# A change to a kernel

A Trainium2 kernel in Tile. Each change is traced through the code before it is run; then its result is given, and at the end why.

## The inputs

From the reference program:

~~~python
D_MODEL = 1024
BATCH = 1
SEQ = 256
DEPTH = 4
N_MIXERS = 4
N_S5_LAYERS = (DEPTH + 3) // 4
N_MLSTM_LAYERS = (DEPTH + 2) // 4
N_FOX_LAYERS = (DEPTH + 1) // 4
N_RWKV_LAYERS = DEPTH // 4
NORM_EPS = 1e-6
D_FF = 4 * D_MODEL
S5_GROUP_CH = 16
S5_GROUPS = D_MODEL // S5_GROUP_CH
S5_STATE = 64
S5_DT_MIN = 1e-3
S5_DT_MAX = 1e-1
M_HEADS = 8
M_V_DIM = D_MODEL // M_HEADS
M_QK_DIM = M_V_DIM // 2
M_CONV = 4
M_CHUNK = 64
M_NORM_EPS = 1e-6
ML_IN = 2 * M_HEADS * M_QK_DIM + 2 * M_HEADS * M_V_DIM + 2 * M_HEADS
F_HEAD_DIM = 64
F_HEADS = D_MODEL // F_HEAD_DIM
F_QBLOCK = 128
F_IN = 4 * F_HEADS * F_HEAD_DIM + F_HEADS
R_HEAD_DIM = 64
R_HEADS = D_MODEL // R_HEAD_DIM
R_DECAY_LORA = int(max(32, round(1.8 * D_MODEL ** 0.5 / 32) * 32))
R_AAA_LORA = int(max(32, round(1.8 * D_MODEL ** 0.5 / 32) * 32))
R_GATE_LORA = int(max(32, round(0.6 * D_MODEL ** 0.8 / 32) * 32))
R_LN_EPS = 64e-5
R_IN = 3 * D_MODEL + R_DECAY_LORA + R_AAA_LORA + R_GATE_LORA
~~~

The reference program's inputs, by name, type and shape:

~~~text
x: float32 [1, 256, 1024]
mlp_norm_g: float32 [4, 1024]
mlp_w_up: float32 [4, 1024, 4096]
mlp_w_down: float32 [4, 4096, 1024]
final_norm_g: float32 [1024]
s5_norm_g: float32 [1, 1024]
s5_a_re: float32 [1, 64, 64]
s5_a_im: float32 [1, 64, 64]
s5_log_dt: float32 [1, 64]
s5_b_re: float32 [1, 64, 64, 16]
s5_b_im: float32 [1, 64, 64, 16]
s5_c_re: float32 [1, 64, 16, 64]
s5_c_im: float32 [1, 64, 16, 64]
s5_d: float32 [1, 1024]
s5_w_glu: float32 [1, 1024, 2048]
s5_b_glu: float32 [1, 2048]
ml_norm_g: float32 [1, 1024]
ml_w_in: float32 [1, 1024, 3088]
ml_conv_w: float32 [1, 4, 1024]
ml_conv_b: float32 [1, 1024]
ml_b_i: float32 [1, 8]
ml_b_f: float32 [1, 8]
ml_head_g: float32 [1, 1024]
ml_w_out: float32 [1, 1024, 1024]
fox_norm_g: float32 [1, 1024]
fox_w_in: float32 [1, 1024, 4112]
fox_b_f: float32 [1, 16]
fox_w_out: float32 [1, 1024, 1024]
rw_norm_g: float32 [1, 1024]
rw_mu: float32 [1, 6, 1024]
rw_w_in: float32 [1, 1024, 3360]
rw_w0: float32 [1, 1024]
rw_w_up: float32 [1, 64, 1024]
rw_a0: float32 [1, 1024]
rw_a_up: float32 [1, 64, 1024]
rw_g_up: float32 [1, 160, 1024]
rw_k_k: float32 [1, 1024]
rw_k_a: float32 [1, 1024]
rw_r_k: float32 [1, 16, 64]
rw_ln_g: float32 [1, 1024]
rw_ln_b: float32 [1, 1024]
rw_w_out: float32 [1, 1024, 1024]
~~~

## The kernel

This version passes the check below. Parts that the changes do not touch are left out, as marked.

~~~python
from contextlib import ExitStack
import numpy as np
import concourse.bass as bass
import concourse.tile as tile
from concourse import mybir
F32 = mybir.dt.float32
F32R = mybir.dt.float32r
U8 = mybir.dt.uint8
AF = mybir.ActivationFunctionType
ALU = mybir.AluOpType
AX = mybir.AxisListType
PSUM = bass.MemoryType.PSUM
# ... lines 13 to 19 left out
        self.at = None
class Clock:
# ... lines 22 to 34 left out
    def box(a):
# ... lines 36 to 39 left out
        off, ps = a.bass_ap.offset, ap[0][0]
# ... lines 41 to 53 left out
        for w, xs in ((False, ins), (True, outs)):
# ... lines 55 to 137 left out
        ev.at = max(self.clock.mark, self.cur)
# ... lines 139 to 192 left out
class Trunk:
    def __init__(self, ctx, tc, i, o):
# ... lines 195 to 218 left out
        self.ident = self.const.tile([128, 128], F32, name="ident")
# ... lines 220 to 225 left out
    def ps(self, name="ps", tag=None):
        self.nps += 1
        return self.pp.tile([128, 512], F32, name=name, tag=tag or self.tags[self.nps % len(self.tags)])
# ... lines 229 to 246 left out
    def turn(self, out, in_, rows):
        ident = self.ident[rows, rows]
        if out.start_partition() == 0:
            self.nc.tensor.transpose(out, in_, ident)
        else:
            self.nc.tensor.matmul(out, in_, ident, start=True, stop=True)
# ... lines 253 to 258 left out
    def meansq(self):
# ... lines 260 to 265 left out
        ss = self.sm.tile([128, 2], F32, name="ss", tag="ss")
# ... lines 267 to 278 left out
    def turned(self, n, accs=False):
        ps = []
# ... lines 281 to 317 left out
        nc.scalar.copy(out=rb, in_=p[:, :T])
# ... lines 319 to 334 left out
    def lead(self, groups, xhl, out):
        nc = self.nc
        ps = [self.ps("pa") for _ in groups]
# ... lines 338 to 379 left out
    def resid(self, acc, tt, n, scale=None):
# ... lines 381 to 387 left out
    def tail(self, acc, last, scale=None, pool=None):
# ... lines 389 to 399 left out
        def add(tt, n):
# ... lines 401 to 453 left out
    def final(self):
# ... lines 455 to 458 left out
        for tt in range(2):
            for n in range(2):
                s = slice(n * 512, (n + 1) * 512)
# ... lines 462 to 468 left out
def s5(K):
    nc, i = K.nc, K.i
    od = Order(K, "s5")
    R = (slice(0, 64), slice(64, 128))
    with ExitStack() as st:
        P = lambda **k: st.enter_context(K.tc.tile_pool(**k))
        one = P(name="s51", bufs=1)
        dbl = P(name="s52", bufs=2)
        tt_, ts_, stt = nc.vector.tensor_tensor, nc.vector.tensor_scalar, nc.vector.scalar_tensor_tensor
        M, A, S = ALU.mult, ALU.add, ALU.subtract
# ... lines 479 to 487 left out
        braw = K.ev.tile([36, 512], F32, name="braw", tag="lo")
        nc.gpsimd.memset(braw, 0.0)
        for o in (0, 32):
            nc.sync.dma_start(out=braw[o:o + 4], in_=i["s5_b_glu"])
        bsel = K.ev.tile([36, 4, 128], F32, name="bsel", tag="lo")
        nc.sync.dma_start(out=bsel, in_=i["s5_bsel"])
        x4 = one.tile([128, 32, 64], F32, name="x4")
        nc.sync.dma_start(out=x4, in_=i["s5_x"])
        v = {}
        def new(n):
            v[n] = one.tile([128, 32], F32, name="v_" + n)
            return v[n]
        ar, ai = par[:, 0], par[:, 1]
        dt = new("dt")
        nc.scalar.activation(out=dt, in_=par[:, 2], func=AF.Exp)
        tt_(out=new("lr"), in0=dt, in1=ar, op=M)
        tt_(out=new("th"), in0=dt, in1=ai, op=M)
        nc.scalar.activation(out=new("mag"), in_=v["lr"], func=AF.Exp)
        nc.scalar.activation(out=new("mag4"), in_=v["lr"], func=AF.Exp, scale=4.0)
        big = 12582912.0
        ts_(out=new("k"), in0=v["th"], scalar1=float(0.5 / np.pi), scalar2=big, op0=M, op1=A)
        ts_(out=v["k"], in0=v["k"], scalar1=-big, scalar2=None, op0=A)
        r = v["th"]
        for c in (6.28125, 0.0019350051879882812, 3.019916050561733e-07):
            stt(out=r, in0=v["k"], scalar=-c, in1=r, op0=M, op1=A)
        ts_(out=r, in0=r, scalar1=3.1415925, scalar2=-3.1415925, op0=ALU.min, op1=ALU.max)
        nc.scalar.activation(out=new("ra"), in_=r, func=AF.Abs)
        ts_(out=v["ra"], in0=v["ra"], scalar1=-1.0, scalar2=float(np.pi / 2), op0=M, op1=A)
# ... lines 516 to 519 left out
        tt_(out=pw[:, 0, :, 0], in0=v["mag"], in1=v["cs"], op=M)
        tt_(out=pw[:, 1, :, 0], in0=v["mag"], in1=v["sn"], op=M)
        def tt_(out, in0, in1, op):
            for n in range(2 if len(out.shape) == 5 else 0):
                nc.vector.tensor_tensor(out=out[:, n], in0=in0[:, n], in1=in1[:, n], op=op)
            if len(out.shape) < 5:
                nc.vector.tensor_tensor(out=out, in0=in0, in1=in1, op=op)
        def cmul(o, a, b, t):
            tt_(out=o, in0=a[0], in1=b, op=M)
            tt_(out=t, in0=a[1], in1=b, op=M)
            tt_(out=o[:, 0], in0=o[:, 0], in1=t[:, 1], op=S)
            tt_(out=o[:, 1], in0=o[:, 1], in1=t[:, 0], op=A)
        ri = lambda f: (f(0), f(1))
        p1 = ri(lambda n: pw[:, n, :, 0])
        w2 = lambda a, n: a.unsqueeze(1).broadcast_to([128, 2, 32, n])
        cmul(pw[:, :, :, 1:2], ri(lambda n: w2(pw[:, n, :, 0:1], 1)), pw[:, :, :, 0:1], tmp[:, :, :, 0:1])
        cmul(pw[:, :, :, 2:], ri(lambda n: w2(pw[:, n, :, 1:2].broadcast_to([128, 32, 2]), 2)), pw[:, :, :, :2], tmp)
        tt_(out=new("inv"), in0=ar, in1=ar, op=M)
        tt_(out=new("i2"), in0=ai, in1=ai, op=M)
        tt_(out=v["inv"], in0=v["inv"], in1=v["i2"], op=A)
# ... lines 540 to 544 left out
        tt_(out=cr, in0=v["zr"], in1=ar, op=M)
        tt_(out=new("c2"), in0=p1[1], in1=ai, op=M)
        tt_(out=cr, in0=cr, in1=v["c2"], op=A)
        tt_(out=cr, in0=cr, in1=v["inv"], op=M)
        tt_(out=ci, in0=p1[1], in1=ar, op=M)
        tt_(out=v["c2"], in0=v["zr"], in1=ai, op=M)
        tt_(out=ci, in0=ci, in1=v["c2"], op=S)
        tt_(out=ci, in0=ci, in1=v["inv"], op=M)
        cmul(cp[:, :, :, 1:], ri(lambda n: w2(pw[:, n, :, :3], 3)), cp[:, :, :, 0:1].broadcast_to([128, 2, 32, 3]), ct)
        nc.gpsimd.tensor_tensor(out=dg[:, 0], in0=dg[:, 0], in1=dg[:, 1], op=M)
        rb = K.rstd_row(K.rstd())
        rm = K.ev.tile([128, 64, 4], F32, name="rm", tag="hi")
        rs = one.tile([128, 64], F32, name="rs")
# ... lines 558 to 568 left out
        bk = 1.5 * 2.0 ** 9
        ts_(out=ang, in0=r, scalar1=float(2 / np.pi), scalar2=None, op0=M)
        ts_(out=hi, in0=ang, scalar1=bk, scalar2=None, op0=A)
        ts_(out=hi, in0=hi, scalar1=-bk, scalar2=None, op0=A)
        for n, c in enumerate((6.28125, 0.0019350051879882812, 3.019916050561733e-07)):
            stt(out=lo, in0=hi, scalar=-c / 4, in1=lo if n else r, op0=M, op1=A)
        ts_(out=lo, in0=lo, scalar1=float(2 / np.pi), scalar2=None, op0=M)
# ... lines 576 to 579 left out
        Vv, win, wi, qq, ss_ = {}, {}, {}, {}, {}
        g3 = lambda a: a.unsqueeze(1).unsqueeze(4).broadcast_to(s4)
        b3 = lambda a: a.unsqueeze(3).broadcast_to(s4)
        evs = lambda: [Event() for _ in range(4)]
        kt_ev, in_ev, turn_ev, out_ev, scan_ev, y_ev, g_ev = [evs() for _ in range(7)]
        def turning(q):
            if q > 1:
                yield scan_ev[q - 2]
            gs = slice(8 * q, 8 * q + 8)
            f, turns = rot[:, 1, gs], rot[:, 0, gs]
            lon = dbl.tile([128, 8, 64], F32, name="lon", tag="lon", bufs=1)
            for g in range(8):
                at = lambda a: a[:, 8 * q + g:8 * q + g + 1]
                nc.scalar.activation(out=turns[:, g], in_=iota, func=AF.Copy, scale=at(hi))
                nc.scalar.activation(out=f[:, g], in_=iota, func=AF.Identity, scale=at(ang), bias=bigc)
                nc.scalar.activation(out=lon[:, g], in_=iota, func=AF.Copy, scale=at(lo))
            yield
            stt(out=f, in0=f, scalar=-big, in1=turns, op0=A, op1=S)
            tt_(out=f, in0=f, in1=lon, op=S)
# ... lines 599 to 602 left out
            nc.scalar.activation(out=c, in_=c, func=AF.Sin, scale=float(-2 * np.pi), bias=qpi)
            nc.scalar.activation(out=f, in_=f, func=AF.Sin, scale=float(-2 * np.pi))
            od.fire(turn_ev[q])
        def inmap(q):
            if q > 1:
                yield kt_ev[q - 2]
            gs = slice(8 * q, 8 * q + 8)
            e = dbl.tile(s4, F32, name="E", tag="E")
            cbd = cbds[q % 2]
            for g2 in range(2):
                nc.scalar.copy(out=cbd[R[g2], 0, :, g2], in_=bc[R[g2], 2, gs])
                nc.scalar.mul(cbd[R[g2], 1, :, g2], bc[R[g2], 3, gs], -1.0)
            skip = dbl.tile([64, 8, 2, 16], F32, name="skip", tag="skip")
            nc.gpsimd.tensor_tensor(out=skip, in0=dg[:, 0, gs].unsqueeze(3).broadcast_to([64, 8, 2, 16]),
                                    in1=hmask[:64].unsqueeze(1).unsqueeze(1).broadcast_to([64, 8, 2, 16]), op=M)
            t = dbl.tile(s4, F32, name="t4", tag="t4", bufs=1)
            bg = dbl.tile([128, 2, 8, 16], F32, name="bg", tag="bg", bufs=1)
            tt_(out=bg, in0=bc[:, :2, gs], in1=bc[:, 4, gs].unsqueeze(1).broadcast_to([128, 2, 8, 16]), op=M)
            cmul(e, ri(lambda n: g3(cp[:, n, gs])), b3(bg), t)
            yield
# ... lines 623 to 634 stand in the diff
                yield scan_ev[q - 2]
            qq[q] = dbl.tile([128, 2, 8, 64], F32, name="qq", tag="qq")
            for n in range(2):
# ... lines 638 to 644 stand in the diff
                yield
            pk = K.ps("kt")[:64, :256].rearrange("p (g a h) -> p g a h", g=8, a=2)
            for g in range(8):
                for n in range(2):
                    nc.tensor.matmul(pk[:, g].rearrange("p a h -> p (a h)"), flat(e[:, n, g]),
                                     cbd[:, n, g].rearrange("p a h -> p (a h)"), start=(g + n == 0), stop=False)
# ... lines 651 to 658 stand in the diff
                yield y_ev[q - 2]
            p = K.ps("wi").rearrange("p (j g h) -> p j g h", j=4, g=8)
            for j in range(4):
                nc.tensor.matmul(p[:, j].rearrange("p g h -> p (g h)"), sel[:, j], kt.rearrange("p g h -> p (g h)"),
                                 start=True, stop=True)
            wi[q] = dbl.tile([128, 8, 4, 16], F32, name="wi", tag="wi")
            nc.scalar.copy(out=wi[q], in_=p.rearrange("p j g h -> p g j h"))
        def outmap(q):
            if q > 1:
                yield y_ev[q - 2]
            gs = slice(8 * q, 8 * q + 8)
            o = Vv[q] = Vb[:, q % 2]
            t = dbl.tile(s4, F32, name="t4", tag="t4", bufs=1)
            tt_(out=o, in0=g3(pw[:, 0, gs]), in1=b3(bc[:, 2:4, gs]), op=M)
            tt_(out=t, in0=g3(pw[:, 1, gs]), in1=b3(bc[:, 2:4, gs]), op=M)
            tt_(out=o[:, 0], in0=o[:, 0], in1=t[:, 1], op=S)
            stt(out=o[:, 1], in0=o[:, 1], scalar=-1.0, in1=t[:, 0], op0=M, op1=S)
        def scan(q):
            yield in_ev[q]
            yield turn_ev[q]
            if q > 1:
                yield y_ev[q - 2]
            gs = slice(8 * q, 8 * q + 8)
            c, s = rot[:, 0, gs], rot[:, 1, gs]
            dec = dbl.tile([128, 8, 64], F32, name="dec", tag="dec")
            nc.scalar.copy(out=dec, in_=v["mag4"][:, gs].unsqueeze(2).broadcast_to([128, 8, 64]))
            nc.gpsimd.memset(dec[:, :, 0:1], 0.0)
            w = dbl.tile([128, 2, 8, 64], F32, name="w", tag="w", bufs=1)
            t = dbl.tile([128, 2, 8, 64], F32, name="t", tag="t", bufs=1)
            c2, s2 = [a.unsqueeze(1).broadcast_to([128, 2, 8, 64]) for a in (c, s)]
            tt_(out=w, in0=qq[q], in1=c2, op=M)
            tt_(out=t, in0=qq[q], in1=s2, op=M)
            tt_(out=w[:, 0], in0=w[:, 0], in1=t[:, 1], op=A)
            tt_(out=w[:, 1], in0=w[:, 1], in1=t[:, 0], op=S)
            yield
            f = lambda a: a.rearrange("p g n -> p (g n)")
            for n in range(2):
                nc.vector.tensor_tensor_scan(out=f(t[:, n]), data0=f(dec), data1=f(w[:, n]), initial=0.0, op0=M, op1=A)
            ss = ss_[q] = dbl.tile([128, 2, 8, 65], F32, name="ss", tag="ss")
            nc.gpsimd.memset(ss[:, :, :, 0:1], 0.0)
            yield
            cmul(ss[:, :, :, 1:], (c2, s2), t, w)
            od.fire(scan_ev[q])
        def outputs(q):
            yield scan_ev[q]
            yield outs[q]
            yield ins[q]
            ss = ss_[q]
            p = K.ps("y").rearrange("p (g n) -> p g n", g=8)
# ... lines 708 to 714 stand in the diff
            y = K.ev.tile([128, 8, 64], F32, name="y", tag="r")
            nc.scalar.activation(out=y, in_=p, func=AF.Gelu_apprx_tanh)
            bounce = K.dram.tile([128, 512], F32, name=f"s5_y{q}")
            nc.scalar.dma_start(out=bounce, in_=y.rearrange("p g n -> p (g n)"))
            ym = K.ev.tile([128, 2, 4, 64], F32, name="ym", tag="hi")
            nc.scalar.dma_start(out=ym.rearrange("p a j n -> p (a j) n"),
                                in_=bounce.rearrange("(a h) (g n) -> (h g) a n", h=16, n=64))
            yield
            for n in range(2):
                k = 2 * q + n
                nat = ym[:, n].rearrange("p j n -> p n j")
                nc.scalar.copy(out=gx[:, k].rearrange("p (n j) -> p n j", j=4), in_=nat)
                nc.scalar.copy(out=ghl[:, k, 0], in_=gx[:, k])
            yield
            for n in range(2):
                k = 2 * q + n
                tt_(out=ghl[:, k, 1], in0=gx[:, k], in1=ghl[:, k, 0].bitcast(F32), op=S)
            od.fire(g_ev[q])
        def bias(acc, r):
# ... lines 734 to 736 left out
        def gated(acc, r, tt):
            fs = slice(r * 512, (r + 1) * 512)
            z = K.ev.tile([128, 512], F32, name="z2", tag="s")
            z1 = K.ev.tile([128, 512], F32, name="z1", tag="r")
            nc.scalar.activation(out=z, in_=acc[2 * tt + 1], func=AF.Tanh, scale=0.5)
            stt(out=z1, in0=z, scalar=1.0, in1=acc[2 * tt], op0=A, op1=M)
            stt(out=K.h[tt][:, fs], in0=z1, scalar=0.5, in1=K.h[tt][:, fs], op0=M, op1=A)
        acc0, acc1 = K.accs(), []
        def glu0():
            yield bias_ev
            bias(acc0, 0)
# ... lines 748 to 761 left out
        def glu1():
            for ev in y_ev:
                yield ev
            acc1.extend([K.pp.tile([128, 512], F32, name=f"g{n}", tag=("ps", "pa")[n % 2]) for n in range(4)])
            bias(acc1, 1)
# ... lines 767 to 769 left out
        def pre():
            nc.scalar.copy(out=two_, in_=bsel)
            nc.scalar.copy(out=bhl, in_=braw)
            tt_(out=bhl[32:36], in0=braw[32:36], in1=bhl[32:36].bitcast(F32), op=S)
        tt_(out=rm, in0=rb.rearrange("p (n s) -> p n s", s=4), in1=smask.unsqueeze(1).broadcast_to([128, 64, 4]), op=M)
# ... lines 775 to 815 left out
def fox(K):
    nc, i = K.nc, K.i
    od = Order(K, "fox")
    with ExitStack() as st:
        P = lambda **k: st.enter_context(K.tc.tile_pool(**k))
        one = P(name="fx1", bufs=1)
        dbl = P(name="fx2", bufs=2)
# ... lines 823 to 828 left out
        bias = [one.tile([128, 16, 128], F32, name="bias0"), one.tile([128, 16, T], F32, name="bias1")]
# ... lines 830 to 835 left out
        def gates(pf):
# ... lines 837 to 865 left out
        def v_evac(k, p):
            nc.scalar.activation(out=v[:, k // 2, (k % 2) * 512:(k % 2 + 1) * 512], in_=p, func=AF.Identity,
                                 scale=rh[:, k // 2:k // 2 + 1])
        def attend(qk, pair, j):
# ... lines 870 to 880 left out
            for e_ in range(2):
# ... lines 882 to 885 left out
                rs = dbl.tile([128, 2], F32, name="rs", tag="rs", bufs=4)
                for tt in range(2):
                    o, n = 128 * tt, 128 * (tt + 1)
                    nc.vector.tensor_tensor_reduce(out=p[:, o:o + n], in0=sc[e_][:, o:o + n], in1=bias[tt][:, hd, :n],
                                                   scale=1.0, scalar=-3.0e38, op0=ALU.add, op1=ALU.max,
# ... lines 891 to 976 left out
        K.tail(acc, last, pool=P(name="fx3", bufs=2))
def mlstm(K):
    nc, i = K.nc, K.i
    od = Order(K, "mlstm")
    V = VEC
    with ExitStack() as st:
        P = lambda **k: st.enter_context(K.tc.tile_pool(**k))
        one = P(name="ml1", bufs=1)
        dbl = P(name="ml2", bufs=2)
# ... lines 986 to 1005 left out
        def gates(pf):
# ... lines 1007 to 1042 left out
        def conv(b, p):
# ... lines 1044 to 1048 left out
            for j in range(2):
                ft = 2 * b + j
                w = lambda n: K.vecs[:, cw + n * KT + ft:cw + n * KT + ft + 1]
                nc.scalar.activation(out=a[:, j], in_=zp[:, j, :T], func=AF.Identity, scale=w(0),
                                     bias=K.vecs[:, cb + ft:cb + ft + 1])
# ... lines 1054 to 1084 left out
        def outp(b):
# ... lines 1086 to 1090 left out
            yn = dbl.tile([128, 2, 2, 128], F32, name="yn", tag="yn")
# ... lines 1092 to 1113 left out
            py = K.ps("py")
# ... lines 1115 to 1165 left out
        K.tail(acc, last, pool=P(name="ml3", bufs=2))
def rwkv(K):
    nc, i = K.nc, K.i
    od = Order(K, "rwkv")
    V = VEC
    SHAPE4 = [128, 4, 4, 64]
    R = (slice(0, 64), slice(64, 128))
    with ExitStack() as st:
        P = lambda **k: st.enter_context(K.tc.tile_pool(**k))
        one = P(name="rw1", bufs=1)
        dbl = P(name="rw2", bufs=2)
        col = lambda n, c: K.vecs[:, V[n] + c:V[n] + c + 1]
# ... lines 1178 to 1214 left out
        bk, bkT = [None] * 4, [None] * 4
        prod, bv = [None] * 4, [None] * 4
        sv = one.tile([128, 2, 2, 4, 4, 64], F32, name="sv")
# ... lines 1218 to 1224 left out
        yn, rbm, Yt = [None] * 2, [None] * 2, [None] * 2
# ... lines 1226 to 1228 left out
        bank = lambda n, k: K.pacc.tile([128, 512], F32, name=n, tag=f"acc{k}")
        u3 = lambda t: t.rearrange("p a c t -> p (a c) t")
        def k_part(b, xk):
            hf, ps0 = b // 2, slice(2 * (b % 2), 2 * (b % 2) + 2)
            bk[b] = one.tile([128, 2, 4, 2, 64], F32, name="bk", tag="bk", bufs=5)
            t4 = lambda n, **k: K.ev.tile([128, 2, 4, 64], F32, name=n, **k)
            flat = lambda t: t.rearrange("p a c t -> p (a c t)")
# ... lines 1236 to 1242 left out
            for j in range(2):
                js = slice(j * T, (j + 1) * T)
# ... lines 1245 to 1248 left out
            for j in range(2):
                js = slice(j * T, (j + 1) * T)
# ... lines 1251 to 1262 left out
            pk = out[0]
            pk4 = pk.rearrange("p (a c t) -> p a c t", a=2, c=4)
            kr = t4("kr", tag="lo")
            for j in range(2):
                nc.scalar.activation(out=flat(kr)[:, j * T:(j + 1) * T], in_=pk[:, j * T:(j + 1) * T], func=AF.Identity,
                                     scale=col("rw_k_k", 2 * b + j))
# ... lines 1269 to 1271 left out
            for j in range(2):
                nc.scalar.activation(out=km[:, j], in_=tha[:, j], func=AF.Identity, scale=dcol(16, 2 * b + j),
                                     bias=dcol(24, 2 * b + j))
            nc.vector.tensor_tensor(out=km, in0=km, in1=pk4, op=ALU.mult)
            for e in range(2):
                nc.vector.tensor_tensor(out=bk[b][R[e], :, :, 1 - e], in0=km[R[e]], in1=E2[R[e]], op=ALU.mult)
            tmp["km", b] = km
            def rest():
                yield WAIT
                pn = K.ps("pn", "ps")
                nc.tensor.matmul(pn, bones, flat(sq), start=True, stop=True)
                rn = t4("rn", tag="s")
                nc.vector.tensor_scalar(out=flat(rn), in0=pn, scalar1=1e-24, scalar2=None, op0=ALU.max)
                nc.scalar.activation(out=rn, in_=rn, func=AF.Ln)
                nc.scalar.activation(out=rn, in_=rn, func=AF.Exp, scale=-0.5)
                yield WAIT
                nc.vector.tensor_tensor(out=kr, in0=kr, in1=rn, op=ALU.mult)
                nc.vector.scalar_tensor_tensor(out=tha, in0=tha, scalar=1.0, in1=kr, op0=ALU.add, op1=ALU.mult)
                for e in range(2):
                    nc.vector.scalar_tensor_tensor(out=X[hf][R[e], e, ps0, :, :64], in0=kr[R[e]], scalar=-1.0,
                                                   in1=E1[R[e], :, :, :64], op0=ALU.mult, op1=ALU.mult)
                    nc.vector.scalar_tensor_tensor(out=bk[b][R[e], :, :, e], in0=tha[R[e]], scalar=0.5, in1=E2[R[e]],
# ... lines 1294 to 1297 left out
        def r_part(b, xr):
            hf, ps0 = b // 2, slice(2 * (b % 2), 2 * (b % 2) + 2)
# ... lines 1300 to 1303 left out
            for e in range(2):
                nc.vector.tensor_tensor(out=X[hf][R[e], e, ps0, :, 64:], in0=pr[R[e]], in1=E1[R[e], :, :, 1:], op=ALU.mult)
            prod[b] = km
            for j in range(2):
                nc.vector.scalar_tensor_tensor(out=prod[b][:, j], in0=pr[:, j], scalar=col("rw_r_k", 2 * b + j), in1=km[:, j],
# ... lines 1309 to 1311 left out
        def v_part(b, xv):
            hf, p0 = b // 2, 2 * (b % 2)
            out = []
            yield from K.projN(two(i["rw_v"], b), xv, out)
            vt = K.ev.tile([128, 2, 4, 64], F32, name="vt", tag="s")
            nc.scalar.copy(out=vt.rearrange("p a c t -> p (a c t)"), in_=out[0])
            def rest():
# ... lines 1319 to 1331 stand in the diff
                od.fire(v_ev[b])
                yield GO
            od.spawn(f"v{b}", rest())
        def inner(hf):
            yield ready[hf]
            for ev in kks[2 * hf:2 * hf + 2]:
# ... lines 1338 to 1341 left out
            for p in range(4):
                ms = [bank(f"m{hf}", 2 * (p % 2) + e).rearrange("p (c t) -> p c t", c=4) for e in range(2)]
                for c in range(4):
                    for e in range(2):
                        nc.tensor.matmul(ms[e][:, c], bk[2 * hf + p // 2][R[e], p % 2, c].rearrange("p a t -> p (a t)"),
                                         x[R[e], e, p, c], start=True, stop=True)
                for e in range(2):
                    m = ms[e]
                    kr, br = R[1 - e], R[e]
                    nc.scalar.copy(out=ar[br, p], in_=m[br, :, :64])
                    nc.vector.tensor_tensor(out=x[kr, e, p], in0=m[kr], in1=mask[kr].unsqueeze(1).broadcast_to([64, 4, 128]),
                                            op=ALU.mult)
                    nc.scalar.copy(out=rb_[br, p], in_=m[br, :, 64:])
                yield WAIT if p % 2 else GO
            for e in range(2):
                nc.gpsimd.affine_select(out=u3(rb_)[R[e]], in_=u3(rb_)[R[e]], pattern=[[0, 16], [1, 64]],
# ... lines 1358 to 1361 left out
            for q in range(4):
# ... lines 1363 to 1365 left out
                else:
                    nc.vector.scalar_tensor_tensor(out=cp, in0=src, scalar=m, in1=cp, op0=ALU.mult, op1=ALU.add)
            ad = K.dram.tile([16, 8, 16, 16], F32, name=f"rw_a{hf}")
            yield WAIT
            nc.scalar.dma_start(out=ad.rearrange("s d u t -> d s (u t)"), in_=cp.rearrange("p u t -> p (u t)"))
            blk = one.tile([128, 16, 16], F32, name="blk")
            yield WAIT
# ... lines 1373 to 1385 stand in the diff
            pd = one.tile([128, 16, 16], F32, name="pd", tag="pd")
            nc.gpsimd.memset(yx, 0.0)
            nc.gpsimd.memset(yx.rearrange("p c m t -> p (c m t)")[:, ::33], 1.0)
            yield WAIT
            for t in range(1, 16):
                nc.vector.tensor_tensor(out=pd[:, :t, :t], in0=yb[:, :t, :t],
                                        in1=blk[:, :t, t].unsqueeze(1).broadcast_to([128, t, t]), op=ALU.mult)
                nc.vector.tensor_reduce(out=yb[:, :t, t], in_=pd[:, :t, :t], axis=AX.X, op=ALU.add)
# ... lines 1394 to 1403 left out
            for g in range(2):
                aus.append(dbl.tile([128, 8, 64], F32, name="au", tag="zs", bufs=3))
                nc.vector.tensor_tensor(out=aus[g], in0=u3(ar)[:, 8 * g:8 * g + 8],
                                        in1=mask_a.unsqueeze(1).broadcast_to([128, 8, 64]), op=ALU.mult)
# ... lines 1408 to 1411 left out
            nc.vector.tensor_tensor(out=Xu.rearrange("p u (q t) -> p u q t", q=4),
                                    in0=cmp[:, :, 1].unsqueeze(2).broadcast_to([128, 16, 4, 16]),
                                    in1=mask_d.unsqueeze(1).unsqueeze(3).broadcast_to([128, 16, 4, 16]), op=ALU.mult)
            for q in range(4):
                nc.scalar.activation(out=Yu[:, :, 16 * q:16 * q + 16], in_=cmp[:, :, 0], func=AF.Copy,
                                     scale=mask_d[:, q:q + 1])
            yield WAIT
            for g in range(2):
                us = slice(8 * g, 8 * g + 8)
                au = aus[g]
                z = bank(f"z{hf}", 2 * hf).rearrange("p (u t) -> p u t", u=8)
                for u in range(8):
                    for e in range(2):
                        nc.tensor.matmul(z[R[e], u], au[R[e], u], Xu[R[e], 8 * g + u], start=True, stop=True)
                zs = dbl.tile([128, 8, 64], F32, name="zs", tag="zs", bufs=3)
                nc.scalar.copy(out=zs, in_=z)
                yield WAIT
                dx_ = bank(f"dx{hf}", 2 * hf + 1).rearrange("p (u t) -> p u t", u=8)
                dy = bank(f"dy{hf}", 2 * hf).rearrange("p (u t) -> p u t", u=8)
                for u in range(8):
                    for e in range(2):
                        nc.tensor.matmul(dx_[R[e], u], Yu[R[e], 8 * g + u], zs[R[e], u], start=True, stop=True)
                for u in range(8):
                    for e in range(2):
                        nc.tensor.matmul(dy[R[e], u], zs[R[e], u], Yu[R[e], 8 * g + u], start=True, stop=True)
                nc.vector.tensor_tensor(out=Xu[:, us], in0=Xu[:, us], in1=dx_, op=ALU.add)
                nc.vector.tensor_tensor(out=Yu[:, us], in0=Yu[:, us], in1=dy, op=ALU.add)
                yield GO
            yield WAIT
            z = bank(f"z2{hf}", 2 * hf).rearrange("p (u t) -> p u t", u=16)
# ... lines 1442 to 1462 left out
        def over():
# ... lines 1464 to 1470 left out
            for c in range(4):
# ... lines 1472 to 1484 left out
                nc.scalar.copy(out=s8(0, c), in_=b8(b3[R[0]]))
                nc.vector.tensor_copy(out=s8(1, c), in_=b8(b3[R[1]]))
                yield WAIT
                if c < 3:
                    b4 = bk8("b4", 0)
                    for hf, p, e in pairs:
                        nc.tensor.matmul(b4[R[e], 4 * hf + p], bkT[2 * hf + p // 2][:, e, p % 2, c], sv[:, hf, e, p, c], start=True, stop=True)
                    eb = eL[:, :, c].unsqueeze(2).broadcast_to([128, 8, 64])
                    sn = K.ev.tile([128, 8, 64], F32, name="sc", tag="s")
                    src = b4
                    if sc is not None:
                        nc.vector.tensor_tensor(out=sc, in0=sc, in1=b4, op=ALU.add)
                        src = sc
                    for e in range(2):
                        nc.vector.tensor_tensor(out=s8(e, c + 1), in0=b8(src[R[e]]), in1=b8(eb[R[e]]), op=ALU.mult)
# ... lines 1500 to 1502 left out
                for hf, p, e in pairs:
                    nc.tensor.matmul(b2[R[e], 4 * hf + p], rbm[hf][R[e], p, c], sv[R[e], hf, e, p, c], start=False, stop=(hf * 4 + p == 7))
                od.spawn(f"n{c}", norm(c, b2))
                yield WAIT
        def norm(c, b2):
# ... lines 1508 to 1512 left out
            rs = dbl.tile([128, 8], F32, name="rs", tag="rs")
            nb = dbl.tile([128, 8], F32, name="nb", tag="nb")
            nc.vector.tensor_scalar(out=rs, in0=mv[:, :, 1], scalar1=64e-5, scalar2=None, op0=ALU.add)
            K.rsqrt(rs, rs)
            yield WAIT
            nc.vector.scalar_tensor_tensor(out=nb, in0=mv[:, :, 0], scalar=-1.0, in1=rs, op0=ALU.mult, op1=ALU.mult)
            for p in range(8):
                nc.scalar.activation(out=yn[p // 4][:, p % 4, c], in_=b2[:, p], func=AF.Identity, scale=rs[:, p:p + 1],
                                     bias=nb[:, p:p + 1])
# ... lines 1522 to 1524 left out
        gates = [None] * 4
        def gate():
            yield g_ev
            gup = [one.tile([128, D], F32, name="gup", tag="bk", bufs=5) for _ in range(2)]
# ... lines 1529 to 1531 left out
            for b in range(4):
                pg = K.ps("pg", "ps")
                for j in range(2):
                    fs = slice((2 * b + j) * 128, (2 * b + j + 1) * 128)
                    nc.tensor.matmul(pg[:, j * T:(j + 1) * T], gup[0][:, fs], sg[0], start=True, stop=False)
                    nc.tensor.matmul(pg[:, j * T:(j + 1) * T], gup[1][:32, fs], sg[1], start=False, stop=True)
                gates[b] = xm[:, b // 2, 4 * (b % 2):4 * (b % 2) + 2]
                nc.scalar.copy(out=gates[b], in_=pg.rearrange("p (a t) -> p a t", a=2))
                yield GO
        def outp(b):
            hf = b // 2
            yield y_ev
# ... lines 1544 to 1561 stand in the diff
            yield WAIT
            if not acc:
                acc.extend(K.accs())
            if b < 3:
                yield from K.down(acc, two(i["rw_out"], b), hi, lo, b == 0, False)
            else:
                last.extend((two(i["rw_out"], b), hi, lo))
        def main():
# ... lines 1570 to 1572 left out
            nc.scalar.activation(out=tw[R[0]], in_=out[0][R[0], :T], func=AF.Tanh)
# ... lines 1574 to 1576 left out
            nc.scalar.copy(out=tw[R[1]], in_=out[0][R[0], :T])
# ... lines 1578 to 1591 left out
            for n, t in enumerate(sg):
                rows = t.shape[0]
                nc.scalar.activation(out=t, in_=out[0][:rows, n * T:(n + 1) * T], func=AF.Tanh, scale=0.5)
                nc.vector.tensor_scalar(out=t, in0=t, scalar1=0.5, scalar2=0.5, op0=ALU.mult, op1=ALU.add)
            od.fire(g_ev)
        od.spawn("m", main(), 2)
        for hf in range(2):
# ... lines 1599 to 1608 left out
for _n, _c in (("mlp_norm_g", 32), ("fox_norm_g", 8), ("fox_b_f", 1),
               ("ml_norm_g", 8), ("ml_conv_w", 32), ("ml_conv_b", 8), ("ml_b_if", 1), ("ml_head_g", 8),
               ("rw_norm_g", 8), ("rw_mu", 48), ("rw_w0", 8), ("rw_a0", 8), ("rw_k_a", 8), ("rw_k_k", 8), ("rw_r_k", 8),
               ("rw_ln_g", 8), ("rw_ln_b", 8)):
# ... lines 1613 to 1615 left out
def _pk(a):
    a = np.asarray(a)
    a = a.reshape(-1, a.shape[-1] // 128, 128)
    return a.transpose(2, 0, 1).reshape(128, -1)
def _col(a):
    c = np.zeros((128, 1), np.float32)
    c[:a.size, 0] = np.asarray(a).ravel()
    return c
def _layA(w):
    w = np.asarray(w)
# ... lines 1626 to 1629 left out
    return np.ascontiguousarray(w.reshape(KT, 128, n, 128).transpose(2, 1, 0, 3).reshape(n, 128, D))
def _layB(w):
    return np.ascontiguousarray(np.asarray(w).reshape(-1, 128, D))
def layout(inp):
    a = {}
    a["x"] = np.ascontiguousarray(np.asarray(inp["x"]).reshape(2, 128, D))
    a["ident"] = np.eye(128, dtype=np.float32)
    a["mlp_up"] = np.stack([_layA(w) for w in np.asarray(inp["mlp_w_up"])])
    a["mlp_dn"] = np.stack([_layB(w) for w in np.asarray(inp["mlp_w_down"])])
    a["final_g"] = np.ascontiguousarray(inp["final_norm_g"])
    w = np.asarray(inp["fox_w_in"])[0]
# ... lines 1641 to 1644 left out
    a["fox_out"] = _layB(np.asarray(inp["fox_w_out"])[0])
    w = np.asarray(inp["ml_w_in"])[0]
# ... lines 1647 to 1651 left out
    a["ml_out"] = _layB(np.asarray(inp["ml_w_out"])[0])
    bif = np.zeros(128, np.float32)
    bif[:8], bif[32:40] = np.asarray(inp["ml_b_i"])[0], np.asarray(inp["ml_b_f"])[0]
    cols = {"ml_norm_g": _pk(inp["ml_norm_g"]), "ml_conv_w": _pk(np.asarray(inp["ml_conv_w"])[0]),
            "ml_conv_b": _pk(inp["ml_conv_b"]), "ml_b_if": bif[:, None], "ml_head_g": _pk(inp["ml_head_g"])}
    w = np.asarray(inp["rw_w_in"])[0]
# ... lines 1658 to 1660 left out
    nw, na = np.asarray(inp["rw_w_up"]).shape[1], np.asarray(inp["rw_a_up"]).shape[1]
    a["rw_wl"], a["rw_al"] = _layA(w[:, c0:c0 + nw])[0], _layA(w[:, c0 + nw:c0 + nw + na])[0]
    a["rw_gl"] = _layA(w[:, c0 + nw + na:])
    a["rw_up"] = np.concatenate([np.asarray(inp["rw_w_up"])[0], np.asarray(inp["rw_a_up"])[0]], 0)
    a["rw_g_up"] = np.ascontiguousarray(np.asarray(inp["rw_g_up"])[0])
    a["rw_out"] = _layB(np.asarray(inp["rw_w_out"])[0])
    s, t = np.arange(128)[:, None] % 64, np.arange(64)[None, :]
    ma = (s // 32 == t // 32) & (s % 32 < 16) & (t % 32 >= 16)
    bo = np.arange(128)[:, None] // 64 == np.arange(128)[None, :] // 64
    md = s // 16 == np.arange(4)[None, :]
    a["rw_cst"] = np.concatenate([s < t, s <= t, ma, bo, md], 1).astype(np.float32)
    for n in ("norm_g", "mu", "w0", "a0", "k_a", "k_k", "ln_g", "ln_b"):
# ... lines 1673 to 1680 stand in the diff
    gph = lambda t: pair(t).transpose(1, 2, 0, 3).reshape(128, 32, 16)
    ng = np.repeat(np.asarray(inp["s5_norm_g"])[0].reshape(64, 1, 16), 64, 1)
    a["s5_bc"] = np.stack([gph(np.asarray(inp["s5_b_re"])[0]), gph(np.asarray(inp["s5_b_im"])[0]),
                           gph(np.asarray(inp["s5_c_re"])[0].transpose(0, 2, 1)),
                           gph(np.asarray(inp["s5_c_im"])[0].transpose(0, 2, 1)), gph(ng)], 1)
    dg = np.zeros((2, 4, 16, 64), np.float32)
    for n, t in enumerate(("s5_d", "s5_norm_g")):
        dg[n, 0] = np.asarray(inp[t])[0].reshape(64, 16).T
    a["s5_dg"] = np.ascontiguousarray(dg.reshape(2, 64, 32, 2).transpose(1, 0, 2, 3))
    g2, s, hh = [v.ravel() for v in np.meshgrid(np.arange(2), np.arange(4), np.arange(16), indexing="ij")]
    same = (g2[:, None] == g2) & (hh[:, None] == hh)
    sel = [same & (s[:, None] == j - 3 + s) for j in range(4)]
    a["s5_cst"] = np.concatenate(sel + [s[:, None] == 3 - np.arange(4), hh[:, None] == np.arange(16),
                                          np.broadcast_to(np.arange(64), (128, 64))], 1).astype(np.float32)
    a["s5_b_glu"] = np.ascontiguousarray(np.asarray(inp["s5_b_glu"])[0].reshape(4, 512))
    a["s5_bsel"] = np.repeat(1.0 * (np.arange(36)[:, None] % 32 == np.arange(4))[:, :, None], 128, 2).astype(np.float32)
    w = np.asarray(inp["s5_w_glu"])[0].reshape(4, 8, 2, 16, 2 * D).transpose(0, 2, 3, 1, 4).reshape(KT, 128, 2, 2, 512)
    a["s5_w_glu"] = np.ascontiguousarray(w.transpose(3, 0, 1, 2, 4).reshape(2, KT, 128, D))
    cols |= {"mlp_norm_g": _pk(inp["mlp_norm_g"]), "fox_norm_g": _pk(inp["fox_norm_g"]), "fox_b_f": _col(inp["fox_b_f"])}
# ... lines 1700 to 1724 left out
        K = Trunk(ctx, tc, i, o)
        for s, after in zip(stages, stages[1:] + [None]):
# ... lines 1727 to 1731 left out
def kernel(**inputs):
# ... lines 1733 to 1736 left out
    for name, a in layout(inputs).items():
        a = np.ascontiguousarray(a)
# ... lines 1739 to 1745 left out
~~~

## The check

Each version is built for the chip and then run in the instruction-level simulator with its race detector on. The run must end, and the outputs must be finite and agree with the reference within bounds. A version can fail by a data race, a semaphore race, a deadlock, NaN or inf, wrong values, a read of memory that it has not written, or a refusal by the build. The simulator fills memory that was never written with NaN and refuses most reads of bytes that still belong to an earlier tile. Tile gives a tile its slot at its first write; tiles of one tag take their slots in the order in which the code first writes them, while other ready work may be reordered; a deadlock over slots is found when the kernel is built.

## Change 1, to the kernel above

~~~diff
--- before.py
+++ after.py
@@ -623,12 +623,11 @@
             tt_(out=x4[:, gs], in0=x4[:, gs], in1=rs.unsqueeze(1).broadcast_to([128, 8, 64]), op=M)
             yield
             flat = lambda a: a.rearrange("p s h -> p (s h)")
-            w = win[q] = dbl.tile([128, 2, 8, 64], F32, name="win", tag="win")
+            w = win[q] = dbl.tile([128, 2, 4, 128], F32, name="win", tag="win")
             for n in range(2):
-                p = K.ps("et").rearrange("p (g s) -> p g s", g=8)
-                for g in range(8):
-                    for g2 in range(2):
-                        K.turn(p[R[g2], g], flat(e[R[g2], n, g]), R[g2])
+                p = K.ps("et").rearrange("p (m c) -> p m c", m=4)
+                for m in range(4):
+                    nc.tensor.transpose(p[:, m], e[:, n, 2 * m:2 * m + 2].rearrange("p g s h -> p (g s h)"), K.ident)
                 nc.scalar.copy(out=w[:, n], in_=p)
                 yield
             if q > 1:
@@ -638,7 +637,8 @@
                 p = K.ps("q").rearrange("p (g n) -> p g n", g=8)
                 for g in range(8):
                     for g2 in range(2):
-                        nc.tensor.matmul(p[R[g2], g], win[q][R[g2], n, g], x4[R[g2], 8 * q + g], start=True, stop=True)
+                        nc.tensor.matmul(p[R[g2], g], win[q][R[g % 2], n, g // 2, R[g2]], x4[R[g % 2], 8 * q + g // 2 * 2 + g2],
+                                         start=True, stop=True)
                 nc.scalar.copy(out=qq[q][:, n], in_=p)
                 if n:
                     od.fire(in_ev[q])
@@ -651,8 +651,9 @@
             nc.tensor.matmul(pk.rearrange("p g a h -> p (g a h)"), K.ident[:64, :64], skip.rearrange("p g a h -> p (g a h)"),
                              start=False, stop=True)
             kt = dbl.tile([128, 8, 16], F32, name="kt", tag="kt")
-            for g2 in range(2):
-                nc.scalar.copy(out=kt[R[g2]], in_=pk[:, :, g2])
+            for a in range(2):
+                nc.scalar.copy(out=kt[R[a]].rearrange("p (m b) h -> p m b h", b=2),
+                               in_=pk.rearrange("p (m a) b h -> p m a b h", a=2)[:, :, a])
             od.fire(kt_ev[q])
             yield
             if q > 1:
@@ -708,7 +709,7 @@
             for g in range(8):
                 for n in range(3):
                     for g2 in range(2):
-                        a, b = (Vv[q][R[g2], n, g], ss[R[g2], n, g, :64]) if n < 2 else (wi[q][R[g2], g], x4[R[g2], 8 * q + g])
+                        a, b = (Vv[q][R[g2], n, g], ss[R[g2], n, g, :64]) if n < 2 else (wi[q][R[g % 2], g // 2 * 2 + g2], x4[R[g % 2], 8 * q + g // 2 * 2 + g2])
                         nc.tensor.matmul(p[R[g2], g], a.rearrange("p j h -> p (j h)"), b, start=(n == 0), stop=(n == 2))
             od.fire(y_ev[q])
             yield
@@ -1319,13 +1320,15 @@
                 yield WAIT
                 pb = K.ps("pb", "ps")
                 nc.tensor.matmul(pb, bones, prod[b].rearrange("p a c t -> p (a c t)"), start=True, stop=True)
-                pv = K.ps("pv", "ps").rearrange("p (a c t) -> p a c t", a=2, c=4)
+                pv = K.ps("pv", "ps").rearrange("p (a d e t) -> p a d e t", a=2, d=2, e=2)
                 for a in range(2):
-                    for c in range(4):
-                        for e in range(2):
-                            K.turn(pv[R[1 - e], a, c], vt[R[e], a, c], R[e])
+                    for d in range(2):
+                        nc.tensor.transpose(pv[:, a, d].rearrange("p e t -> p (e t)"),
+                                            vt[:, a, 2 * d:2 * d + 2].rearrange("p c t -> p (c t)"), K.ident)
                 for e in range(2):
-                    nc.scalar.copy(out=sv[R[1 - e], hf, e, p0:p0 + 2], in_=pv[R[1 - e]])
+                    for f in range(2):
+                        nc.scalar.copy(out=sv[R[1 - e], hf, e, p0:p0 + 2].rearrange("p a (d f) t -> p a d f t", f=2)[:, :, :, f],
+                                       in_=pv[R[f], :, :, e])
                 bv[b] = prod[b].rearrange("p a c t -> p a (c t)")
                 nc.vector.tensor_tensor(out=prod[b].rearrange("p a c t -> p (a c t)"), in0=pb,
                                         in1=vt.rearrange("p a c t -> p (a c t)"), op=ALU.mult)
@@ -1373,13 +1376,12 @@
             nc.scalar.dma_start(out=blk, in_=ad.rearrange("s d u t -> (d u) s t"))
             for b in (2 * hf, 2 * hf + 1):
                 bkT[b] = one.tile([128, 2, 2, 4, 64], F32, name="bkT", tag="bk", bufs=5)
-                for e in range(2):
-                    t = bank(f"bt{hf}", 2 * hf + e).rearrange("p (u t) -> p u t", u=8)
-                    for p in range(2):
-                        for c in range(4):
-                            nc.tensor.transpose(t[:, p * 4 + c], bk[b][R[e], p, c].rearrange("p a t -> p (a t)"),
-                                                K.ident[R[e], R[e]])
-                    nc.scalar.copy(out=bkT[b][:, e], in_=t.rearrange("p (a c) t -> p a c t", a=2))
+                for p in range(2):
+                    t = bank(f"bt{hf}", 2 * hf + p).rearrange("p (c e t) -> p c e t", c=4, e=2)
+                    for c in range(4):
+                        nc.tensor.transpose(t[:, c].rearrange("p e t -> p (e t)"),
+                                            bk[b][:, p, c].rearrange("p a t -> p (a t)"), K.ident)
+                    nc.scalar.copy(out=bkT[b][:, :, p].rearrange("p e c t -> p c e t"), in_=t)
                     yield GO
             yx = K.ev.tile([128, 16, 2, 16], F32, name="yx", tag="r")
             yb, xb = yx[:, :, 0], yx[:, :, 1]
@@ -1544,18 +1546,22 @@
             yield gate_ev
             if b:
                 yield out_ev[b - 1]
-            py = K.ps("py", "ps").rearrange("p (a c t) -> p a c t", a=2, c=4)
+            py = K.ps("py", "ps").rearrange("p (a d e t) -> p a d e t", a=2, d=2, e=2)
             for a in range(2):
-                for c in range(4):
-                    for e in range(2):
-                        K.turn(py[R[e], a, c], yn[hf][R[e], 2 * (b % 2) + a, c], R[e])
+                for d in range(2):
+                    nc.tensor.transpose(py[:, a, d].rearrange("p e t -> p (e t)"),
+                                        yn[hf][:, 2 * (b % 2) + a, 2 * d:2 * d + 2].rearrange("p c t -> p (c t)"), K.ident)
             y = K.ev.tile([128, 512], F32, name="y", tag="r")
+            y6 = y.rearrange("p (a d f t) -> p a d f t", a=2, d=2, f=2)
             for j in range(2):
                 js = slice(j * T, (j + 1) * T)
-                nc.vector.scalar_tensor_tensor(out=y[:, js], in0=py[:, j].rearrange("p c t -> p (c t)"),
-                                               scalar=col("rw_ln_g", 2 * b + j), in1=bv[b][:, j], op0=ALU.mult, op1=ALU.add)
-                nc.vector.scalar_tensor_tensor(out=y[:, js], in0=y[:, js], scalar=col("rw_ln_b", 2 * b + j),
-                                               in1=gates[b][:, j], op0=ALU.add, op1=ALU.mult)
+                for e in range(2):
+                    for f in range(2):
+                        nc.scalar.activation(out=y6[R[e], j, :, f], in_=py[R[f], j, :, e], func=AF.Identity,
+                                             scale=col("rw_ln_g", 2 * b + j)[R[e]], bias=col("rw_ln_b", 2 * b + j)[R[e]])
+            nc.vector.tensor_tensor(out=y, in0=y, in1=bv[b].rearrange("p a t -> p (a t)"), op=ALU.add)
+            nc.vector.tensor_tensor(out=y.rearrange("p (a t) -> p a t", a=2), in0=y.rearrange("p (a t) -> p a t", a=2),
+                                    in1=gates[b], op=ALU.mult)
             hi = K.ev.tile([128, 512], F32R, name="hi", tag="hi")
             lo = K.ev.tile([128, 512], F32R, name="lo", tag="lo")
             K.split(hi, lo, y)
@@ -1673,8 +1679,8 @@
         cols["rw_" + n] = _pk(inp["rw_" + n])
     cols["rw_r_k"] = _pk(np.asarray(inp["rw_r_k"]).reshape(1, D))
     pair = lambda t: np.asarray(t).reshape((32, 2) + np.asarray(t).shape[1:])
-    x = np.asarray(inp["x"]).reshape(64, 4, 32, 2, 16)
-    a["s5_x"] = np.ascontiguousarray(x[:, ::-1].transpose(3, 1, 4, 2, 0).reshape(128, 32, 64))
+    x = np.asarray(inp["x"]).reshape(64, 4, 16, 2, 2, 16)
+    a["s5_x"] = np.ascontiguousarray(x[:, ::-1].transpose(3, 1, 5, 2, 4, 0).reshape(128, 32, 64))
     gp = lambda t: np.ascontiguousarray(pair(t).transpose(1, 2, 0).reshape(128, 32))
     ldt = np.repeat(np.asarray(inp["s5_log_dt"])[0][:, None], 64, 1)
     a["s5_par"] = np.stack([gp(np.asarray(inp["s5_a_re"])[0]), gp(np.asarray(inp["s5_a_im"])[0]), gp(ldt)], 1)
~~~

### Trace

1. Hunks in order.
- H1 (`inmap`): `win` becomes [128,2,4,128]; sixteen 64×64 turns per `n` become four 128×128 transposes into bank "et".
- H2: "q" matmul operands move to rows `R[g % 2]`; output stays `p[R[g2], g]`.
- H3: `kt` copies re-indexed from `pk`.
- H4 (`outputs`): the `n == 2` operands `wi`, `x4` move to `R[g % 2]`; bank "y".
- H5 (`v_part`): `pv` by full transposes; four ScalarE copies into `sv`.
- H6 (`inner`): `bkT` by full transposes, bank tag `acc{2*hf+p}`.
- H7 (`outp`): `py` by full transposes; four activations per `j`, two `tensor_tensor`.
- H8 (`layout`): `s5_x` re-laid.

2. H8. Old: partition (g2,s,h), pair index G, group 2G+g2. New: reshape (n,s,m',b,c,h), group 4m'+2b+c; `transpose(3, 1, 5, 2, 4, 0)` gives partition (b,s,h), free index 2m'+c. So `x4[R[b], 2m'+c]` holds group 4m'+2b+c. The `rs` scaling depends on partition only through s, and the `gs` slice of quarter q still holds groups 16q..16q+15.

3. H1. `e[:, n, 2m:2m+2]` is 128 partitions (g2,state) by 128 columns (gl,s,h). The transpose leaves partitions (gl,s,h), columns (g2,state), 4×128 = 512 fp32, one bank, fully written. `win[R[gl], n, m, R[g2]]` is pair 2m+gl, half g2. Size is unchanged at 1024 floats.

4. H2 values. For local g, g2: group 16q+2g+g2 = 16q+4(g//2)+2(g%2)+g2, so b = g%2, c = g2, free index 8q+2(g//2)+g2. The code reads exactly that. q=0, g=3, g2=1: group 7; `x4[R[1], 3]` has m'=1, c=1, b=1, group 7. q=3, g=7, g2=0: index 30, m'=15, b=1, group 62 = 48+14. Both operands start on the same partition.

5. H2 banks. The old loop paired row tile `R[g2]` with output partitions `R[g2]`, so each PSUM quadrant of bank "q" was written from one row tile only. The new sequence (row start, output start):
- g=0: (0,0), (0,64)
- g=1: (64,0), (64,64)
- g=2: (0,0), (0,64)
- g=7: (64,0), (64,64).

Output partitions 0–63 of one bank are now written alternately from row tiles 0 and 64, 64 fp32 columns each. Does anything keep them apart? The Trainium skill, "PSUM — Partial Sum Buffer", states that different row tiles may not access one bank at once, that software must synchronise them, and that two TensorE writes from different row tiles into one bank × quadrant raised the collision error at four or more fp32 columns. The Trainium skill, "TensorE: Matmul & The Clock Gate", states that matmuls start and end in program order but that those on different row groups run concurrently, a few ns apart. In-order ends therefore do not separate them. Tile gives two TensorE instructions queue order only. All sixteen write the single tile `p = K.ps("q")`, at disjoint addresses, with no printed wait or other-engine step between them. g=0,g2=0 (rows 0–63) and g=1,g2=0 (rows 64–127) share quadrants 0–1 with one matmul between. The `Clock` and `Order` bodies are left out; no printed line adds an edge.

6. Is this pattern already in the passing code? The old loop mixes row tiles in a bank but on disjoint quadrants. Where both row tiles write all 128 partitions, the passing code splits banks by `e`: `ms = [bank(f"m{hf}", 2 * (p % 2) + e) ...]` and the old `bank(f"bt{hf}", 2 * hf + e)`. `b4[R[e], ...]` uses full 128-row operands. The crossed pairing with both row tiles writing one output half of a bank is new in the printed code. Finding: an unordered PSUM bank conflict, first at q=0, n=0.

7. H3. `pk` is indexed (g, half, h). New: `kt[R[a], 2m+b] = pk[:, 2m+a, b]`. Both halves, all 8×16 columns written; partition shift 0→64 for a=1 with 64 partitions on ScalarE. `sel` keeps the partition half (`same` requires equal g2), so `wi[R[a], 2m+b]` belongs to pair 2m+a, half b.

8. H4. `wi[q][R[g % 2], g // 2 * 2 + g2]` is pair g, half g2, matching `x4` of step 4. Accumulation bits: for each g, `start` at n=0 clears the bank's bits on the quadrants `R[g2]`, after group g−1 has finished; values hold. Banks: g=1, n=1, g2=0 writes partitions 0–63 from rows 0–63; g=1, n=2, g2=0 writes the same bytes from rows 64–127. For even g the same happens at g2=1: n=1 from rows 64, n=2 from rows 0. The same bank × quadrant is written from different row tiles under queue order alone: a second instance, met after `scan_ev[q]`, later than step 5.

9. H5. `vt[:, a, 2d:2d+2]` transposes to partitions (f,t), columns (e,ch), with c = 2d+f. The copy writes `sv[R[1-e], hf, e, p0+a, 2d+f, ch] = pv[R[f], a, d, e, ch]`; the old content was token on partition, channel on free, for head e. Equal. The four (e,f) copies cover the old region; all are on ScalarE, with three free dims each.

10. H6. `bk[b][:, p, c]` has partitions (e,ch), columns (a,t). Transposed: partitions (a,t), columns (e,ch). `bkT[:, e, p, c] = t[:, c, e]` equals the old `t[:, p*4+c]` for head e. Tags: hf=0 gives acc0, acc1; hf=1 gives acc2, acc3, the same set, with two `yield GO` per b. Full-array transposes use no row tiles.

11. H7. Old: `py[R[e], a, c]` = transpose of `yn[R[e], ·, c]` (partition (e,t), free ch), giving (e,ch) by t. New transpose: partitions (f,ch), columns (e,t). `y6[R[e], j, d, f, t] = py[R[f], j, d, e, t]` is head e, chunk 2d+f, partition ch: correct. Scale and bias rows `R[e]` follow the output's channels. Old formula ((py·g + bv) + b)·gate; new ((py·g + b) + bv)·gate, equal up to rounding. When e≠f the PSUM input starts at 64f while scale, bias and output start at 64e. The printed `tw[R[1]]` copy shows only a shifted copy without pointers; for ScalarE pointer operands on another start partition the Trainium skill does not say, so a build refusal here is possible but not shown. `y` is fully written by eight activations before VectorE reads it, ordered by Tile. The `tensor_tensor` inputs all start at partition 0.

12. Weighing. All index maps close, no byte is read unwritten, and space is unchanged. The pointer-partition question of step 11 would come first at build, but rests on an unstated rule. The crossed row-tile writes of steps 5 and 8 follow from printed lines and occur on every schedule, since the matmuls into each bank have queue order alone. The forecast is a PSUM bank conflict reported at the "q" matmuls of `inmap(0)`.

Verdict before the run: it fails with a data race (chance of passing: 30 in 100).

### Result

The version failed with a data race.

~~~text
PsumBankConflict: PSUM bank conflict (core 0): PE WRITE(q_322) and the earlier PE WRITE(q_322) both use PSUM bank 7, partitions 0-31, and nothing orders them: the earlier instruction is PE instruction #11 and engine PE is only synchronized with PE instructions through #9. PSUM collision: two Tensor Engine matmuls from different row tiles (stationary operands at SBUF partitions 0 and 64, tiling mode 64x64) write the same PSUM bank quadrant (partitions 0-63 and 0-63) without ordering. The PE array runs different row tiles of one tiling mode concurrently; on trn2 this is NRT error 1004 (PSUM_COLLISION) at 4 or more fp32 columns per matmul and silently wrong sums at 1-2 columns.
Prior Instruction I-323 :  PE Matmult wait:S[Activation_49]>=44 out=[dt.float32@q_322_set:[[512, 64], [1, 64]]] in=[dt.float32@x4_118_set:[[2048, 64], [1, 64]], dt.float32@win_278_set:[[1024, 64], [1, 64]]] start_tensor_calc=True stop_tensor_calc=True tile_size=(64, 64) tile_position=(0, 0) 
Current Instruction I-325 :  PE Matmult out=[dt.float32@q_322_set+64:[[512, 64], [1, 64]]] in=[dt.float32@x4_118_set+131072:[[2048, 64], [1, 64]], dt.float32@win_278_set+65536:[[1024, 64], [1, 64]]] start_tensor_calc=True stop_tensor_calc=True tile_size=(64, 64) tile_position=(64, 0) 
~~~

## Trying a fix

Step 5 found it: I-323 is `g=0, g2=0`, stationary rows 0; I-325 is `g=1, g2=0`, rows 64 (`win_278_set+65536`), both writing partitions 0-63 of `q_322`. Step 8's "y" crossing is the same slip. Each needs one row tile per bank quadrant.

~~~diff
--- before.py
+++ after.py
@@ -634,12 +634,13 @@
                 yield scan_ev[q - 2]
             qq[q] = dbl.tile([128, 2, 8, 64], F32, name="qq", tag="qq")
-            for n in range(2):
-                p = K.ps("q").rearrange("p (g n) -> p g n", g=8)
-                for g in range(8):
-                    for g2 in range(2):
-                        nc.tensor.matmul(p[R[g2], g], win[q][R[g % 2], n, g // 2, R[g2]], x4[R[g % 2], 8 * q + g // 2 * 2 + g2],
-                                         start=True, stop=True)
-                nc.scalar.copy(out=qq[q][:, n], in_=p)
-                if n:
+            for b in range(2):
+                p = K.ps("q").rearrange("p (n m s) -> p n m s", n=2, m=4)
+                for n in range(2):
+                    for m in range(4):
+                        for g2 in range(2):
+                            nc.tensor.matmul(p[R[g2], n, m], win[q][R[b], n, m, R[g2]], x4[R[b], 8 * q + 2 * m + g2],
+                                             start=True, stop=True)
+                nc.scalar.copy(out=qq[q].rearrange("p n (m b) s -> p n m b s", b=2)[:, :, :, b], in_=p)
+                if b:
                     od.fire(in_ev[q])
                 yield
@@ -707,12 +708,19 @@
             ss = ss_[q]
             p = K.ps("y").rearrange("p (g n) -> p g n", g=8)
+            px = K.ps("yx")[:, :256].rearrange("p (m n) -> p m n", m=4)
             for g in range(8):
                 for n in range(3):
                     for g2 in range(2):
                         a, b = (Vv[q][R[g2], n, g], ss[R[g2], n, g, :64]) if n < 2 else (wi[q][R[g % 2], g // 2 * 2 + g2], x4[R[g % 2], 8 * q + g // 2 * 2 + g2])
-                        nc.tensor.matmul(p[R[g2], g], a.rearrange("p j h -> p (j h)"), b, start=(n == 0), stop=(n == 2))
+                        cross = g % 2 != g2
+                        nc.tensor.matmul(px[R[g2], g // 2] if cross and n == 2 else p[R[g2], g], a.rearrange("p j h -> p (j h)"), b,
+                                         start=(n == 0 or (cross and n == 2)), stop=(n == 2 or (cross and n == 1)))
             od.fire(y_ev[q])
             yield
             y = K.ev.tile([128, 8, 64], F32, name="y", tag="r")
+            nc.scalar.copy(out=y[:, :4], in_=px)
+            p4 = p.rearrange("p (m b) n -> p m b n", b=2)
+            for g2 in range(2):
+                tt_(out=p4[R[g2], :, 1 - g2], in0=p4[R[g2], :, 1 - g2], in1=y[R[g2], :4], op=A)
             nc.scalar.activation(out=y, in_=p, func=AF.Gelu_apprx_tanh)
             bounce = K.dram.tile([128, 512], F32, name=f"s5_y{q}")
~~~

Each "q" bank now serves one row tile `b`, still two banks per quarter. In "y", crossed products go to `px`, whose quadrants see only the opposite row tile; all 128 by 256 values are written, staged in `y` and added once. New risk: `outputs` holds a second PSUM bank, so slots could deadlock. The first fault may also have hidden one in `rwkv`. A pass is likelier than not. Chance of passing: 73 in 100.

The patched version passed the check.

The run confirms that both crossings, in "q" and in "y", pass once separated; it was not run on a chip. The patch cures the fault: each bank × quadrant of "q", "y" and "yx" is now written from one row tile, by placement and not by a wait between the matmuls. It gives up TensorE's accumulation of the crossed "y" products: VectorE now adds them into the "y" bank, and `outputs` takes a second bank, a copy and two adds per quarter. No deadlock over slots appeared. The "y" hunks were not tested alone.

## Why change 1 failed

The deciding rule is in the message and was cited in step 5: different row tiles of one tiling mode run concurrently and must not write one bank × quadrant unordered. Before the change the "q" loop tied operand rows and output partitions to the same `g2`, so each quadrant saw one row tile; the `n == 2` operands in `outputs` did the same.

A chip would be harmed too: each of these matmuls writes 64 fp32 columns, and the message names error 1004 at four or more.

The trace in hindsight. The forecast was right, and step 5 decided it. Its doubt over the left-out `Clock` and `Order` is settled: the message says nothing orders the pair. Step 11's doubt is settled for the check, since the patched version, which keeps the crossed ScalarE pointer operands, was built and passed; their behaviour on a chip was not tested. Step 8's crossing was never reached in the failing run, and the patched version removes it, so its own failure is not shown. Steps 6 and 11 rested partly on left-out shapes of `ms` operands and `yn`.

To carry over. When a change moves the SBUF rows or the output partitions of matmuls whose operands have 64 rows or fewer, list the (row start, output start) pair of each matmul into one PSUM bank, and check that no bank × quadrant is written from two row tiles of one tiling mode under queue order alone.
